# A change to a kernel

A Trainium2 kernel in Tile. Each change is traced through the code before it is run; then its result is given, and at the end why.

## The inputs

From the reference program:

~~~python
D_MODEL = 2048
BATCH = 1
SEQ = 256
DEPTH = 1
P_DIM = 256
EPS = 1e-6
NEG = -1e30
BRANCH_WIDTH = 2048
N_BRANCH = 3
A_INNER = BRANCH_WIDTH
A_HEAD_DIM = 64
A_HEADS = A_INNER // A_HEAD_DIM
A_GROUPS = 8
A_STATE = 128
A_CONV = 4
A_CONV_CH = A_INNER + 2 * A_GROUPS * A_STATE
A_CHUNK = 128
B_HEADS = 16
B_KV_HEADS = 4
B_HEAD_DIM = BRANCH_WIDTH // B_HEADS
B_KV_DIM = B_KV_HEADS * B_HEAD_DIM
CMP_LEN = 32
CMP_STRIDE = 16
CMP_HIDDEN = 256
SEL_LEN = 64
SEL_TOPK = 16
SEL_LOCAL = 2
WINDOW = 512
Q_BLOCK = 128
C_HEADS = 8
C_HEAD_DIM = BRANCH_WIDTH // C_HEADS
C_CHUNK = 128
ROPE_BASE = 10000.0
IN_SIZES = (
    A_INNER, A_INNER, A_GROUPS * A_STATE, A_GROUPS * A_STATE, A_HEADS,
    BRANCH_WIDTH, B_KV_DIM, B_KV_DIM, B_KV_DIM, B_KV_DIM, B_KV_DIM, B_KV_DIM, 3 * B_HEADS, BRANCH_WIDTH,
    BRANCH_WIDTH, BRANCH_WIDTH, BRANCH_WIDTH, BRANCH_WIDTH,
    N_BRANCH * D_MODEL,
)
IN_DIM = sum(IN_SIZES)
kernel_name = 'hybrid_ssd_nsa_retention_block'
~~~

The reference program's inputs, by name, type and shape:

~~~text
x: float32 [1, 256, 2048]
p: float32 [1, 1, 256, 256]
norm_pre: float32 [1, 2048]
norm_post: float32 [1, 2048]
w_in: float32 [1, 2048, 27728]
conv_w: float32 [1, 4, 4096]
conv_b: float32 [1, 4096]
dt_bias: float32 [1, 32]
a_log: float32 [1, 32]
d_skip: float32 [1, 32]
ssm_norm: float32 [1, 2048]
cmp_pe: float32 [1, 2, 32, 128]
cmp_w1: float32 [1, 2, 4096, 256]
cmp_w2: float32 [1, 2, 256, 128]
ret_norm: float32 [1, 2048]
w_branch: float32 [1, 3, 2048, 2048]
w_out: float32 [1, 2048, 2048]
ple_proj: float32 [1, 256, 2048]
ple_gate: float32 [1, 2048, 2048]
ple_norm: float32 [1, 2048]
~~~

## The kernel

This version passes the check below. Parts that the changes do not touch are left out, as marked.

~~~python
from contextlib import ExitStack
import numpy as np
import concourse.bass as bass
import concourse.tile as tile
from concourse import mybir
F32 = mybir.dt.float32
F32R = mybir.dt.float32r
AF = mybir.ActivationFunctionType
ALU = mybir.AluOpType
AX = mybir.AxisListType
P = 128
D = 2048
KT = D // P
T = 256
EPS = 1e-6
NEG = -1e30
CH = 512
OFF = dict(xa=0, za=2048, ba=4096, ca=5120, dta=6144, q=6176, kc=8224, vc=8736, ks=9248, vs=9760,
           kw=10272, vw=10784, gb=11296, zb=11344, qc=13392, kcc=15440, vcc=17488, zc=19536, gm=21584)
def plan():
    s = []
    def add(kind, n):
        s.extend(((kind, n), j) for j in range(4))
    def mix(a, b):
        for j in range(4):
            s.append((a, j))
            s.append((b, j))
    for kind, cnt in (("ba", 2), ("ca", 2), ("xa", 4), ("za", 4)):
        for n in range(cnt):
            add(kind, n)
            if kind == "ba" and n == 0:
                s.append((("sm", 0), 0))
    add("gmA", 0)
    for n in range(4):
        if n < 3:
            add("gmA", n + 1)
        add("wA", n)
    add("kc", 0)
    add("vc", 0)
    mix(("ks", 0), ("cmp", 0))
    mix(("vs", 0), ("cmp", 1))
    add("kw", 0)
    add("vw", 0)
    for n in range(4):
        add("q", n)
        add("zb", n)
    add("gmB", 0)
    add("qc", 0)
    for n in range(4):
        if n < 3:
            add("gmB", n + 1)
        add("wB", n)
    for n in range(4):
        if n:
            add("qc", n)
        add("kcc", n)
        add("vcc", n)
    for n in range(4):
        add("zc", n)
    for n in range(4):
        add("gmC", n)
    for n in range(4):
        add("wC", n)
    for n in range(4):
        add("wo", n)
    s.append((("pp", 0), 0))
    s.append((("pp", 0), 1))
    for n in range(4):
        add("pg", n)
    return s
class K:
    pass
def build(ctx, tc, I, out, LA=3, SA=2, HB=4, WARM=9):
    nc = tc.nc
    ST = plan()
    NP = len(ST)
    SM = ST.index((("sm", 0), 0))
    const = ctx.enter_context(tc.tile_pool(name="const", bufs=1))
    big = ctx.enter_context(tc.tile_pool(name="big", bufs=1))
    stream = ctx.enter_context(tc.tile_pool(name="stream", bufs=1))
    work = ctx.enter_context(tc.tile_pool(name="work", bufs=1))
    psum = ctx.enter_context(tc.tile_pool(name="psum", bufs=1, space=bass.MemoryType.PSUM))
    _n = [0]
    def nm(x):
        _n[0] += 1
        return f"{x}_{_n[0]}"
    def W(tag, shape, bufs=2, dt=F32):
        return work.tile(shape, dt, name=nm(tag), tag=tag, bufs=bufs)
    def BIG(tag, shape, dt=F32):
        return big.tile(shape, dt, name=nm(tag), tag=tag, bufs=1)
    def PS(tag, shape, bufs):
        return psum.tile(shape, F32, name=nm(tag), tag=tag, bufs=bufs)
    def mmbank():
        return PS("mm", [P, CH], 4)
    def tpbank(shape):
        return PS("tp", shape, 2)
    def bgbank(shape):
        return PS("bg", shape, 2)
    nodep = mybir.DependencyInfo(mybir.DependencyClass.NoSync, mybir.DependencyReason.DATA)
    class Chain:
        def __init__(self):
            self.last = None
        def mm(self, o, lhsT, rhs, start, stop):
            i = nc.tensor.matmul(o, lhsT, rhs, start=start, stop=stop)
            ins = getattr(i, "ins", i)
            if self.last is not None:
                tc.add_manual_dep(ins, self.last, nodep, reason="accumulation groups of a bank in order")
            self.last = ins.name
    def mm1(o, lhsT, rhs):
        nc.tensor.matmul(o, lhsT, rhs, start=True, stop=True)
    cst = const.tile([P, I["cst"].shape[1]], F32, name="cst")
    vec = const.tile([P, I["vec"].shape[1]], F32, name="vec")
    npre = const.tile([P, KT], F32, name="npre")
    nc.scalar.dma_start(npre, I["npre"])
    CP = K()
    o = 0
    for n, shp in CST:
        w = int(np.prod(shp))
        ap = cst[:, o:o + w]
        if len(shp) == 2:
            ap = ap.rearrange("p (a b) -> p a b", a=shp[0])
        setattr(CP, n, ap)
        o += w
    V = K()
    o = 0
    for n, shp in VEC:
        w = int(np.prod(shp))
        ap = vec[:, o:o + w]
        if len(shp) == 2:
            ap = ap.rearrange("p (a b) -> p a b", a=shp[0])
        elif len(shp) == 3:
            ap = ap.rearrange("p (a b c) -> p a b c", a=shp[0], b=shp[1])
        setattr(V, n, ap)
        o += w
    ident = CP.ident
    mhalf = const.tile([P, 1], F32, name="mhalf")
    nc.vector.memset(mhalf, -0.5)
    ones = const.tile([P, 1], F32, name="ones")
    nc.vector.memset(ones, 1.0)
    ld = const.tile([P, 1], F32, name="ld")
    nc.scalar.activation(ld, ones, AF.Copy)
    def rsqrt(dst, src, n):
        w = src.shape[-1]
        t = W("rs", [P, w], 2)
        nc.vector.tensor_scalar(t, src, 1.0 / n, EPS, ALU.mult, ALU.add)
        nc.gpsimd.tensor_tensor(out=dst, in0=t, in1=mhalf.to_broadcast([P, w]), op=ALU.pow)
    def tr(dst, src, k=P):
        nc.tensor.transpose(dst, src, ident[0:k, 0:k])
    raw = {}
    spl = {}
    def load(s):
        if ST[s][0][0] == "sm":
            raw[s] = stream.tile([P, KT, 80], F32, name=nm("raw"), tag="raw", bufs=3)
            nc.sync.dma_start(raw[s], I["ws"])
            return
        raw[s] = stream.tile([P, 4 * CH], F32, name=nm("raw"), tag="raw", bufs=3)
        if s < 4:
            return
        nc.sync.dma_start(raw[s], I["wst"][s if s < SM else s - 1])
    def split(s):
        if ST[s][0][0] == "sm":
            hi, lo = BIG("mg", [P, 2, KT, 80], F32R), None
            hi, lo = hi[:, 0], hi[:, 1]
            nc.scalar.activation(hi, raw[s], AF.Copy)
            nc.vector.tensor_sub(lo, raw[s], hi.bitcast(F32))
            spl[s] = (hi, lo)
            del raw[s]
            return
        hs, ls = [], []
        for h in range(2):
            hi = stream.tile([P, 2 * CH], F32R, name=nm("hi"), tag="hi", bufs=HB)
            lo = stream.tile([P, 2 * CH], F32R, name=nm("lo"), tag="lo", bufs=HB)
            hs.append(hi)
            ls.append(lo)
            if s >= 4:
                r = raw[s][:, h * 2 * CH:(h + 1) * 2 * CH]
                nc.scalar.activation(hi, r, AF.Copy)
                nc.vector.tensor_sub(lo, r, hi.bitcast(F32))
        spl[s] = (hs, ls)
        if s >= 4:
            del raw[s]
    xh = BIG("xh", [P, KT, T], F32R)
    xl = BIG("xl", [P, KT, T], F32R)
    xtr = BIG("yh", [P, KT, T])
    xsq = BIG("yl", [P, KT, T])
    ssq = BIG("y", [P, 2, T])
    wz = W("u1", [P, CH], 2, mybir.dt.bfloat16)
    nc.vector.memset(wz, 0.0)
    wps = bgbank([P, CH])
    for i in range(WARM):
        nc.tensor.matmul(wps, wz[:, 0:P], wz, start=True, stop=True)
    def first(q):
        load(q)
        step = 1 if q == 0 else 2
        for k in range(0, 4, step):
            kk = slice(4 * q + k, 4 * q + k + step)
            nc.sync.dma_start(xtr[:, kk, :], I["xT"][:, kk, :])
            nc.sync.dma_start(raw[q][:, k * CH:(k + step) * CH], I["wst"][q][:, k * CH:(k + step) * CH])
    def first_split(q):
        split(q)
        hs, ls = spl[q]
        for k in range(4):
            kk = 4 * q + k
            nc.scalar.activation(xh[:, kk, :], xtr[:, kk, :], AF.Copy, scale=npre[:, kk:kk + 1])
            nc.vector.scalar_tensor_tensor(xl[:, kk, :], xtr[:, kk, :], npre[:, kk:kk + 1], xh[:, kk, :].bitcast(F32),
                                           ALU.mult, ALU.subtract)
            r = raw[q][:, k * CH:(k + 1) * CH]
            hi = hs[k // 2][:, (k % 2) * CH:(k % 2 + 1) * CH]
            nc.scalar.activation(hi, r, AF.Copy)
            nc.vector.tensor_sub(ls[k // 2][:, (k % 2) * CH:(k % 2 + 1) * CH], r, hi.bitcast(F32))
        del raw[q]
    rstd = const.tile([P, 2], F32, name="rstd")
    rsc = const.tile([P, 2], F32, name="rsc")
    qsc = const.tile([P, 2, 8], F32, name="qsc")
    ksc = const.tile([P, 2, 8], F32, name="ksc")
    selr = const.tile([P, 32], F32R, name="selr")
    def stats():
        for k in range(0, KT, 2):
            nc.scalar.activation(xsq[:, k:k + 2, :], xtr[:, k:k + 2, :], AF.Square)
            if k == 0:
                continue
            nc.gpsimd.tensor_tensor(out=ssq, in0=xsq[:, 0:2, :] if k == 2 else ssq, in1=xsq[:, k:k + 2, :], op=ALU.add)
        ps = bgbank([P, 2])
        ch = Chain()
        for t in range(2):
            for i in range(2):
                ch.mm(ps[:, t:t + 1], ssq[:, i, t * P:(t + 1) * P], ones, i == 0, i == 1)
        rsqrt(rstd, ps, D)
        nc.vector.tensor_scalar_mul(rsc, rstd, 128.0 ** -0.5)
        for t in range(2):
            nc.vector.tensor_scalar_mul(qsc[:, t, :], CP.xi[:, t, :], rk[t])
            nc.vector.tensor_scalar_mul(ksc[:, t, :], CP.gneg[:, t, :], rk[t])
        nc.scalar.activation(selr, CP.sel, AF.Copy)
    rk = [rstd[:, t:t + 1] for t in range(2)]
    sg = const.tile([P, 2, 48], F32, name="sg")
    dt = const.tile([P, 2, 32], F32, name="dt")
    a = const.tile([P, 2, 2, 32], F32, name="a")
    acs = const.tile([P, 2, 32], F32, name="acs")
    acsT = const.tile([P, 2, P], F32R, name="acsT")
    nc.vector.memset(acsT.bitcast(F32), 0.0)
    dend = const.tile([P, 32], F32, name="dend")
    eacs = const.tile([P, 32], F32, name="eacs")
    def small(wsh, wsl):
        ps = mmbank()
        for k in range(KT):
            for i, (x_, w_) in enumerate(((xh, wsh), (xh, wsl), (xl, wsh))):
                nc.tensor.matmul(ps[0:80, 0:T], w_[:, k, :], x_[:, k, :], start=(k == 0 and i == 0),
                                 stop=(k == KT - 1 and i == 2))
        sT = W("u1", [80, T], 2)
        nc.scalar.activation(sT, ps[0:80, 0:T], AF.Copy)
        pst = tpbank([P, 2, 80])
        for t in range(2):
            tr(pst[:, t, :], sT[:, t * P:(t + 1) * P], 80)
        pss = [pst[:, t, :] for t in range(2)]
        v = W("dtv", [P, 2, 32], 1)
        for t in range(2):
            nc.vector.scalar_tensor_tensor(v[:, t, :], pss[t][:, 0:32], rk[t], V.dtb, ALU.mult, ALU.add)
            nc.scalar.activation(sg[:, t, :], pss[t][:, 32:80], AF.Sigmoid, scale=rk[t])
# ... lines 259 to 276 left out
        for t in range(2):
            for i in range(2):
                nc.vector.scalar_tensor_tensor(a[:, t, i, :], ea, -1.0, dt[:, t, :], ALU.mult, ALU.mult)
        ps = bgbank([P, 3, 32])
        mm1(ps[:, 0, :], CP.tri, a[:, 0, 0, :])
        mm1(ps[:, 1, :], CP.tri, a[:, 1, 0, :])
# ... lines 283 to 285 left out
        nc.scalar.activation(eacs, ps[:, 1, :], AF.Exp)
        psT = bgbank([64, 2, P])
        for c in range(2):
            mm1(psT[:, c, :], a[:, c].rearrange("p i h -> p (i h)"), CP.tri)
        nc.scalar.activation(acsT[0:64], psT, AF.Copy)
        nc.vector.tensor_tensor(out=acsT[32:64], in0=psT[32:64], in1=acsT[32:64].bitcast(F32), op=ALU.subtract)
    S = K()
    S.ev = {}
    def evac_raw(ps, scale):
        r = W("ev", [P, CH], 4)
        nc.scalar.activation(r, ps, AF.Copy, scale=scale)
        return r
    def to_T(rows, pair):
        tp = tpbank([P, 2, T])
        for jj in range(2):
            for t in range(2):
                c0 = (2 * pair + jj) * P
                tr(tp[:, jj, t * P:(t + 1) * P], rows[t][:, c0:c0 + P])
        return tp
# ... lines 305 to 317 left out
    def bg_ba(n):
        if n == 0:
            S.BC = BIG("yl", [P, 16, T])
            S.misc = BIG("mg", [P, 2, D])
            S.y = BIG("y", [P, 2, D])
        conv([S.ev["ba", n, t] for t in range(2)], 16 + 4 * n, lambda pr: S.BC[:, 4 * n + 2 * pr:4 * n + 2 * pr + 2, :])
        tp = tpbank([P, 4, P])
        for g in range(4):
            tr(tp[:, g, :], S.BC[:, 4 * n + g, 0:P])
        S.Bn = S.misc[:, 1, 0:1024].rearrange("p (g n) -> p g n", g=8)
        nc.scalar.activation(S.Bn[:, 4 * n:4 * n + 4, :], tp, AF.Copy)
    def bg_ca(n):
        conv([S.ev["ca", n, t] for t in range(2)], 24 + 4 * n,
             lambda pr: S.BC[:, 8 + 4 * n + 2 * pr:8 + 4 * n + 2 * pr + 2, :])
        S.CB = S.misc[:, 0, :].rearrange("p (c g l) -> p c g l", c=2, g=8)
        for c in range(2):
            csl = slice(c * P, (c + 1) * P)
            ps = bgbank([P, 4, P])
            for g in range(4):
                mm1(ps[:, g, :], S.BC[:, 4 * n + g, csl], S.BC[:, 8 + 4 * n + g, csl])
            nc.vector.tensor_tensor(out=S.CB[:, c, 4 * n:4 * n + 4, :], in0=ps,
                                    in1=CP.tri.unsqueeze(1).to_broadcast([P, 4, P]), op=ALU.mult)
    def bg_xa(n):
        xs = [W("u2", [P, 2, T], 2) for _ in range(2)]
        conv([S.ev["xa", n, t] for t in range(2)], 4 * n, lambda pr: xs[pr])
        hsl = slice(8 * n, 8 * n + 8)
        ysl = slice(n * CH, (n + 1) * CH)
        def bc(v):
            return v.unsqueeze(2).to_broadcast([P, 8, 64])
        xdt = []
        for c in range(2):
# ... lines 349 to 354 left out
            nc.vector.tensor_tensor(out=S.y[:, c, ysl].rearrange("p (h d) -> p h d", h=8), in0=tph,
                                    in1=bc(V.dsk[:, hsl]), op=ALU.mult)
            xdt.append(xd)
        xe = W("u3", [P, 8, 64], 4)
        nc.gpsimd.tensor_tensor(out=xe, in0=xdt[0], in1=bc(dend[:, hsl]), op=ALU.mult)
        st = bgbank([P, CH])
        for gi in range(2):
            mm1(st[:, gi * 256:(gi + 1) * 256], S.Bn[:, 2 * n + gi, :],
                xe.rearrange("p h d -> p (h d)")[:, gi * 256:(gi + 1) * 256])
        sts = W("u3", [P, CH], 4)
        nc.scalar.activation(sts, st, AF.Copy)
        yd = [bgbank([P, CH]) for _ in range(2)]
        for gi in range(2):
            g = 2 * n + gi
            M = [W("u5", [P, 4, P], 2) for _ in range(2)]
# ... lines 370 to 385 left out
        for c in range(2):
            nc.vector.tensor_tensor(out=S.y[:, c, ysl], in0=yd[c], in1=S.y[:, c, ysl], op=ALU.add)
        yo = bgbank([P, CH])
        for gi in range(2):
            mm1(yo[:, gi * 256:(gi + 1) * 256], S.BC[:, 8 + 2 * n + gi, P:2 * P], sts[:, gi * 256:(gi + 1) * 256])
        tmp = W("u6", [P, 8, 64], 2)
        nc.vector.tensor_tensor(out=tmp, in0=yo.rearrange("p (h d) -> p h d", h=8), in1=bc(eacs[:, hsl]), op=ALU.mult)
        nc.gpsimd.tensor_tensor(out=S.y[:, 1, ysl], in0=S.y[:, 1, ysl], in1=tmp.rearrange("p h d -> p (h d)"),
                                op=ALU.add)
    def ev_z(ps, n, t):
        sz = W("ev", [P, CH], 4)
        nc.scalar.activation(sz, ps, AF.Silu, scale=rk[t])
        ysl = S.y[:, t, n * CH:(n + 1) * CH]
        nc.vector.tensor_tensor(out=ysl, in0=ysl, in1=sz, op=ALU.mult)
    def put_T(tp, hi, lo, ct, gain):
        if gain is None:
            nc.scalar.activation(hi[:, ct:ct + 2, :], tp, AF.Copy)
            nc.vector.tensor_tensor(out=lo[:, ct:ct + 2, :], in0=tp, in1=hi[:, ct:ct + 2, :].bitcast(F32),
                                    op=ALU.subtract)
        else:
            for jj in range(2):
                c = ct + jj
                nc.scalar.activation(hi[:, c, :], tp[:, jj, :], AF.Copy, scale=gain[:, c:c + 1])
                nc.vector.scalar_tensor_tensor(lo[:, c, :], tp[:, jj, :], gain[:, c:c + 1], hi[:, c, :].bitcast(F32),
                                               ALU.mult, ALU.subtract)
    def bg_z(n, gain):
        if n == 0:
            S.yh = BIG("yh", [P, KT, T], F32R)
            S.yl = BIG("yl", [P, KT, T], F32R)
        for pr in range(2):
            tp = to_T([S.y[:, t, n * CH:(n + 1) * CH] for t in range(2)], pr)
            put_T(tp, S.yh, S.yl, 4 * n + 2 * pr, gain)
    def bg_zb(n):
        for pr in range(2):
            tp = to_T([S.ev["zb", n, t] for t in range(2)], pr)
            sl = slice(4 * n + 2 * pr, 4 * n + 2 * pr + 2)
            nc.vector.tensor_tensor(out=S.y[:, sl, :], in0=S.y[:, sl, :], in1=tp, op=ALU.mult)
        if n < 3:
            return
        S.yh = BIG("yh", [P, KT, T], F32R)
        S.yl = BIG("yl", [P, KT, T], F32R)
        for c in range(0, KT, 2):
            nc.scalar.activation(S.yh[:, c:c + 2, :], S.y[:, c:c + 2, :], AF.Copy)
            nc.vector.tensor_tensor(out=S.yl[:, c:c + 2, :], in0=S.y[:, c:c + 2, :],
                                    in1=S.yh[:, c:c + 2, :].bitcast(F32), op=ALU.subtract)
    def bg_za(n):
        if n == 0:
            S.ssA = W("ssA", [P, 2, 4], 1)
        for t in range(2):
            jk = W("u6", [P, CH], 2)
            nc.scalar.activation(jk, S.y[:, t, n * CH:(n + 1) * CH], AF.Square, accum_out=S.ssA[:, t, n:n + 1])
        bg_z(n, V.ssm)
        if n == 3:
            s2 = W("s2", [P, 2], 1)
            nc.vector.tensor_reduce(s2, S.ssA, AX.X, ALU.add)
            S.rA = const.tile([P, 2], F32, name="rA")
            rsqrt(S.rA, s2, D)
    def bg_k(kind):
        rows = [S.ev[kind, 0, t] for t in range(2)]
        if kind == "ks":
            S.k2 = BIG("yh", [P, 2, 4, 2, 272], F32R)
        for pr in range(2):
            tp = to_T(rows, pr)
            if kind in ("kc", "vc"):
                if pr == 0:
                    S.kcT = W("gate", [P, 4, T], 1)
                nc.scalar.activation(S.kcT[:, 2 * pr:2 * pr + 2, :], tp, AF.Copy)
            else:
                sl = slice(2 * pr, 2 * pr + 2)
                c0 = 0 if kind == "ks" else P
                hi, lo = (S.k2[:, i, sl, :, c0:c0 + P] for i in range(2))
                tpv = tp.rearrange("p g (c n) -> p g c n", c=2)
# ... lines 458 to 481 left out
    def bg_cmpout(i, ps):
        cs = W("u4", [P, 256], 2)
        nc.scalar.activation(cs[0:120, :], ps[0:120, 0:256], AF.Copy)
        hp = bgbank([P, 2, P])
        for kt in range(2):
            mm1(hp[:, kt, :], cs[0:120, kt * P:(kt + 1) * P], S.sid[0:120, :])
        hid = W("u5", [P, 2, P], 2)
        nc.scalar.activation(hid, hp, AF.Silu)
        op = bgbank([P, 4, P])
        ch = Chain()
        if i == 0:
            for kt in range(2):
                ch.mm(op[:, 0, :], S.w2[:, 0, kt, :], hid[:, kt, :], kt == 0, kt == 1)
            src = op[:, 0, :].rearrange("p (g n) -> p g n", g=4)[:, :, 0:16]
            hi, lo = (S.k2[:, i, :, 0, 256:272] for i in range(2))
            nc.scalar.activation(hi, src, AF.Copy)
            nc.vector.tensor_tensor(out=lo, in0=src, in1=hi.bitcast(F32), op=ALU.subtract)
            return
        h8 = []
        for kt in range(2):
            src = hid[:, kt, :].rearrange("p (g n) -> p g n", g=4)[:, :, 0:16]
            h8.append(W("u4", [P, 4, 8, 16], 2))
            nc.vector.tensor_copy(h8[kt], src.unsqueeze(2).to_broadcast([P, 4, 8, 16]))
        for g in range(4):
            for kt in range(2):
                ch.mm(op[:, g, :], h8[kt][:, g].rearrange("p r n -> p (r n)"), S.w2[:, 1, kt, :], kt == 0, kt == 1)
        S.vc2 = W("vc2", [P, 2, 4, P], 1, F32R)
        nc.scalar.activation(S.vc2[:, 0], op, AF.Copy)
        nc.vector.tensor_tensor(out=S.vc2[:, 1], in0=op, in1=S.vc2[:, 0].bitcast(F32), op=ALU.subtract)
        S.bd = [W("bd", [P, 4, P], 2, F32R) for _ in range(2)]
        for bd in S.bd:
            nc.gpsimd.memset(bd.bitcast(F32), 0.0)
# ... lines 514 to 589 left out
        def mix(t, prs, pcT):
            tsl = slice(t * P, (t + 1) * P)
            ob = bgbank([P, 4, P])
            och = Chain()
            for b in range(2):
                for kt in range(t + 1):
                    tp = tpbank([P, 4, P])
                    for r in range(4):
                        tr(tp[:, r, :], prs[r][:, b, kt * P:(kt + 1) * P])
                    ph = W("u1", [P, 4, P], 2, F32R)
                    pl = W("u2", [P, 4, P], 2, F32R)
                    nc.scalar.activation(ph, tp, AF.Copy)
                    nc.vector.tensor_tensor(out=pl, in0=tp, in1=ph.bitcast(F32), op=ALU.subtract)
                    for i, (a_, b_) in enumerate(((0, ph), (0, pl), (1, ph))):
                        och.mm(ob, S.v2[:, a_, b, kt, g * P:(g + 1) * P], b_, b == 0 and kt == 0 and i == 0, False)
            for i in range(2):
                och.mm(ob, S.vc2[:, i, g, :], pcT, False, i == 1)
            nc.scalar.activation(S.y[:, 4 * g:4 * g + 4, tsl], ob, AF.Copy)
# ... lines 608 to 611 left out
    def ev_rot(ps, kind, n, t):
# ... lines 613 to 617 left out
        for h in range(2):
            sc_ = tab[:, t, 2 * n + h:2 * n + h + 1]
            for dst, cs in ((t1, CP.cos), (t2, CP.sin)):
                nc.vector.scalar_tensor_tensor(dst[:, h], psv[:, h], sc_,
                                               cs[:, t, :].unsqueeze(1).to_broadcast([P, 2, P]), ALU.mult, ALU.mult)
        nc.gpsimd.tensor_tensor(out=rot[:, :, 0, :], in0=t1[:, :, 0, :], in1=t2[:, :, 1, :], op=ALU.subtract)
        nc.gpsimd.tensor_tensor(out=rot[:, :, 1, :], in0=t2[:, :, 0, :], in1=t1[:, :, 1, :], op=ALU.add)
        return rot
    def bg_vcc(n):
        if n == 0:
            S.y = BIG("y", [P, 2, D])
        for h in range(2):
            hd = 2 * n + h
            tt = []
            for kind in ("qc", "kcc"):
                rows = [S.ev[kind, n, t].rearrange("p h e d -> p (h e d)") for t in range(2)]
                tp = to_T(rows, h)
                x_ = W("u4" if kind == "qc" else "u5", [P, 2, T], 2)
                nc.scalar.activation(x_, tp, AF.Copy)
                tt.append(x_)
            qT, kT = tt
            sp = bgbank([P, 3, P])
            ch = Chain()
            for c in range(2):
                for d in range(2):
                    ch.mm(sp[:, 0:2, :] if c == 0 else sp[:, 2, :], kT[:, d, c * P:(c + 1) * P], qT[:, d, c * P:], d == 0,
                          d == 1)
            Sm = W("u6", [P, 3, P], 2)
# ... lines 646 to 650 left out
            nc.vector.tensor_tensor(out=S2[:, 1], in0=Sm, in1=S2[:, 0].bitcast(F32), op=ALU.subtract)
            v = [[x_[:, h * 256:(h + 1) * 256] for x_ in S.ev["vcc", n, t]] for t in range(2)]
            ob = bgbank([P, 2, 256])
            ch = Chain()
            for c, j, t in ((0, 0, 0), (1, 1, 0), (1, 2, 1)):
                for i, (a_, b_) in enumerate(((0, 0), (0, 1), (1, 0))):
                    ch.mm(ob[:, c, :], S2[:, a_, j, :], v[t][b_], i == 0 and t == 0, i == 2 and t == c)
            st6 = W("st6", [P, 2, 6], 2)
            mv = W("mv", [P, 2, 2], 2)
            rs = W("rs2", [P, 2], 2)
            for c in range(2):
                nc.vector.bn_stats(st6[:, c, :], ob[:, c, :])
                nc.vector.bn_aggr(mv[:, c, :], st6[:, c, :])
            rsqrt(rs, mv[:, :, 1], 1)
            for c in range(2):
                nc.vector.tensor_scalar(S.y[:, c, hd * 256:(hd + 1) * 256], ob[:, c, :], mv[:, c, 0:1], rs[:, c:c + 1],
                                        ALU.subtract, ALU.mult)
    def ev_w(ps, br, n, t):
        sl = slice(n * CH, (n + 1) * CH)
        g = S.gate[n][t]
        if br == "A":
            if n == 0 and t == 0:
                S.mg = BIG("mg", [P, 2, D])
            nc.vector.scalar_tensor_tensor(S.mg[:, t, sl], ps, S.rA[:, t:t + 1], g, ALU.mult, ALU.mult)
        else:
            tmp = W("u6", [P, CH], 2)
            nc.vector.tensor_tensor(out=tmp, in0=ps, in1=g, op=ALU.mult)
            nc.gpsimd.tensor_tensor(out=S.mg[:, t, sl], in0=S.mg[:, t, sl], in1=tmp, op=ALU.add)
    def ev_gm(ps, br, n, t):
        if t == 0:
            if n == 0:
                S.gate = {}
            if br == "C":
                if n == 0:
                    S.gC = BIG("y", [P, 2, D])
                S.gate[n] = [S.gC[:, i, n * CH:(n + 1) * CH] for i in range(2)]
            else:
                g = W("gate", [P, 2, CH], 1) if n % 2 else None
                S.gate[n] = [g[:, i, :] if g is not None else W("ev", [P, CH], 4) for i in range(2)]
        nc.scalar.activation(S.gate[n][t], ps, AF.Sigmoid, scale=rk[t])
    def bg_wC(n):
        if n == 0:
            S.mh = BIG("xh", [P, KT, T], F32R)
            S.ml = BIG("xl", [P, KT, T], F32R)
        for pr in range(2):
            tp = to_T([S.mg[:, t, n * CH:(n + 1) * CH] for t in range(2)], pr)
            put_T(tp, S.mh, S.ml, 4 * n + 2 * pr, None)
    def ev_wo(ps, n, t):
        if n == 0 and t == 0:
            S.x1 = BIG("mg", [P, 2, D])
            S.xr = BIG("y", [P, 2, D])
            for tt in range(2):
                nc.sync.dma_start(S.xr[:, tt, :], I["xn"][tt])
            S.gn = []
            for m in range(4):
                S.gn.append(W("u3", [P, CH], 4))
                nc.sync.dma_start(S.gn[m], I["npost"][:, m * CH:(m + 1) * CH])
            S.pT = W("u1", [P, 2, T], 2)
            nc.sync.dma_start(S.pT, I["pT"])
            S.ph = W("u4", [P, 2, T], 2, F32R)
            S.pl = W("u4", [P, 2, T], 2, F32R)
# ... lines 712 to 721 left out
        jk = W("u6", [P, CH], 2)
        nc.scalar.activation(jk, ps, AF.Square, accum_out=S.ss1[:, t, n:n + 1])
        nc.vector.tensor_tensor(out=S.x1[:, t, sl], in0=ps, in1=S.gn[n], op=ALU.mult)
        if n == 3:
            if t == 0:
                S.x1h = BIG("yh", [P, KT, T], F32R)
                S.x1l = BIG("yl", [P, KT, T], F32R)
            fin_x1(t)
    def tot(ss, t, dst):
        s = W("tot", [P, 1], 2)
        nc.vector.tensor_reduce(s, ss[:, t, :], AX.X, ALU.add)
        rsqrt(dst[:, t:t + 1], s, D)
    def fin_x1(t):
        tot(S.ss1, t, S.r1)
# ... lines 736 to 746 left out
        for n in range(4):
            sl = slice(n * CH, (n + 1) * CH)
            jk = W("u6", [P, CH], 2)
            nc.scalar.activation(jk, S.x1[:, t, sl], AF.Square, accum_out=S.ss2[:, t, n:n + 1])
        tot(S.ss2, t, S.r2)
    def mm_pp(j, hs, ls):
        if j == 0:
            S.e = BIG("xh", [P, 2, D])
            S.ge = S.e
        S.pn = BIG("xl", [P, D])
        nc.sync.dma_start(S.pn, I["plen"])
        for nn in range(2):
            n = 2 * j + nn
            for t in range(2):
                ps = mmbank()
                tsl = slice(t * P, (t + 1) * P)
                for k in range(2):
                    wh = hs[nn][:, k * CH:(k + 1) * CH]
                    wl = ls[nn][:, k * CH:(k + 1) * CH]
                    for i, (x_, w_) in enumerate(((S.ph, wh), (S.ph, wl), (S.pl, wh))):
                        nc.tensor.matmul(ps, x_[:, k, tsl], w_, start=(k == 0 and i == 0), stop=(k == 1 and i == 2))
                nc.scalar.activation(S.e[:, t, n * CH:(n + 1) * CH], ps, AF.Copy)
    def ev_pg(ps, n, t, half=None):
        c0, w = (n * CH, CH) if half is None else (n * CH + half * 256, 256)
        sl = slice(c0, c0 + w)
        g = W("ev", [P, w], 4)
        nc.scalar.activation(g, ps, AF.Sigmoid, scale=S.r2[:, t:t + 1])
        nc.vector.tensor_tensor(out=g, in0=g, in1=S.e[:, t, sl], op=ALU.mult)
        jk = W("u6", [P, w], 2)
        col = n if half is None else n + half
        nc.scalar.activation(jk, g, AF.Square, accum_out=S.ss3[:, t, col:col + 1])
        nc.vector.tensor_tensor(out=S.ge[:, t, sl], in0=g, in1=S.pn[:, sl], op=ALU.mult)
        if n < 3 or half == 0:
            return
        tot(S.ss3, t, S.r3)
        ot = out[t * P:(t + 1) * P]
        for c0, c1 in ((1408, 1728), (1728, 2048)):
            nc.scalar.activation(S.ge[:, t, c0:c1], S.ge[:, t, c0:c1], AF.Copy, scale=S.r3[:, t:t + 1])
            nc.gpsimd.tensor_tensor(out=S.ge[:, t, c0:c1], in0=S.ge[:, t, c0:c1], in1=S.x1[:, t, c0:c1], op=ALU.add)
        for c0, c1 in ((0, 704), (704, 1408)):
            nc.vector.scalar_tensor_tensor(S.ge[:, t, c0:c1], S.ge[:, t, c0:c1], S.r3[:, t:t + 1], S.x1[:, t, c0:c1],
                                           ALU.mult, ALU.add)
            nc.sync.dma_start(ot[:, c0:c1], S.ge[:, t, c0:c1])
        nc.scalar.dma_start(ot[:, 1408:2048], S.ge[:, t, 1408:2048])
    def evac(ch, ps, t):
        kind, n = ch
        if kind in ("ba", "ca", "xa", "kc", "vc", "ks", "kw"):
            S.ev[kind, n, t] = evac_raw(ps, rk[t])
        elif kind == "vcc":
            hi, lo = (W("ev", [P, CH], 4, F32R) for _ in range(2))
            nc.scalar.activation(hi, ps, AF.Copy, scale=rk[t])
            nc.vector.scalar_tensor_tensor(lo, ps, rk[t], hi.bitcast(F32), ALU.mult, ALU.subtract)
            S.ev[kind, n, t] = hi, lo
        elif kind == "q":
            S.ev[kind, n, t] = evac_raw(ps, rsc[:, t:t + 1])
        elif kind in ("vs", "vw"):
            if kind == "vs" and t == 0:
                S.v2 = BIG("yl", [P, 2, 2, 2, CH], F32R)
            b = 0 if kind == "vs" else 1
            hi = S.v2[:, 0, b, t, :]
            nc.scalar.activation(hi, ps, AF.Copy, scale=rk[t])
            nc.vector.scalar_tensor_tensor(S.v2[:, 1, b, t, :], ps, rk[t], hi.bitcast(F32), ALU.mult, ALU.subtract)
        elif kind in ("qc", "kcc"):
            S.ev[kind, n, t] = ev_rot(ps, kind, n, t)
        elif kind == "zb":
            S.ev[kind, n, t] = W("ev", [P, CH], 4)
            nc.scalar.activation(S.ev[kind, n, t], ps, AF.Silu, scale=rk[t])
        elif kind in ("za", "zc"):
            ev_z(ps, n, t)
        elif kind[:2] == "gm":
            ev_gm(ps, kind[2], n, t)
        elif kind in ("wA", "wB", "wC"):
            ev_w(ps, kind[1], n, t)
        elif kind == "wo":
            ev_wo(ps, n, t)
        elif kind == "pg":
            ev_pg(ps, n, t)
    def after(ch):
        kind, n = ch
        f = {"ba": lambda: bg_ba(n), "ca": lambda: bg_ca(n), "xa": lambda: bg_xa(n), "za": lambda: bg_za(n),
             "kc": lambda: bg_cmpin(0), "vc": lambda: bg_cmpin(1), "ks": lambda: bg_k("ks"), "kw": lambda: bg_k("kw"),
             "q": lambda: bg_q(n), "zb": lambda: bg_zb(n), "vcc": lambda: bg_vcc(n),
             "zc": lambda: bg_z(n, V.ret), "wC": lambda: bg_wC(n)}.get(kind)
        if f:
            f()
    def lhs(kind):
        if kind in ("wA", "wB", "wC"):
            return S.yh, S.yl
        if kind == "wo":
            return S.mh, S.ml
        if kind == "pg":
            return S.x1h, S.x1l
        return xh, xl
    acc = {}
    def mm_part(ch, j, t, hs, ls, half=None):
        H, L = lhs(ch[0])
        key = (ch, t, half)
        if j == 0:
            acc[key] = mmbank() if half is None else bgbank([P, 256])
        ps = acc[key]
        tsl = slice(t * P, (t + 1) * P)
        c0, c1 = (0, CH) if half is None else (half * 256, half * 256 + 256)
        for k in range(4):
            wh, wl = (w[k // 2][:, (k % 2) * CH + c0:(k % 2) * CH + c1] for w in (hs, ls))
            kk = 4 * j + k
            nc.tensor.matmul(ps, H[:, kk, tsl], wh, start=(kk == 0), stop=False)
            nc.tensor.matmul(ps, H[:, kk, tsl], wl, start=False, stop=False)
            nc.tensor.matmul(ps, L[:, kk, tsl], wh, start=False, stop=(kk == KT - 1))
        if j == 3:
            if half is None:
                evac(ch, ps, t)
            else:
                ev_pg(ps, ch[1], t, half)
            del acc[key]
    cacc = {}
    def mm_cmp(i, j, hs, ls):
        if j == 0:
            cacc[i] = bgbank([P, CH])
        ps = cacc[i]
        for l8 in range(8):
            l = 8 * j + l8
            for q, w_ in enumerate((hs, ls)):
                nc.tensor.matmul(ps[0:120, 0:256], S.blk[i][:, l, :], w_[l8 // 4][:, (l8 % 4) * 256:(l8 % 4 + 1) * 256],
                                 start=(l == 0 and q == 0), stop=(l == 31 and q == 1))
        if j == 3:
            bg_cmpout(i, ps)
    for q in range(4):
        first(q)
    nc.sync.dma_start(cst, I["cst"])
    nc.sync.dma_start(vec, I["vec"])
    done = [4, 4]
    pend = []
    def ahead(s):
        while done[0] <= min(s + LA, NP - 1):
            load(done[0])
            done[0] += 1
            while done[1] <= min(s + SA, done[0] - 1):
                split(done[1])
                done[1] += 1
        while done[1] <= min(s + SA, NP - 1):
            split(done[1])
            done[1] += 1
    def flush():
        while pend:
            after(pend.pop(0))
    s = 0
    while s < NP:
        ch, j = ST[s]
        two = (ch == ("wo", 3) and j == 2) or (ch == ("pg", 0) and j == 0) or (ch == ("pg", 3) and j == 2)
        if s < 4:
            first_split(s)
            if s == 1:
                stats()
        ahead(s)
        if ch[0] == "cmp":
            flush()
            mm_cmp(ch[1], j, *spl[s])
        elif ch[0] == "sm":
            flush()
            small(*spl[s])
        elif ch[0] == "pp":
            mm_pp(j, *spl[s])
        elif two:
            ahead(s + 1)
            with tc.manual_schedule(engines={nc.tensor.engine}) if ch == ("pg", 3) else ExitStack():
                for t, half in ((0, None), (1, 0), (1, 1)) if ch == ("pg", 3) else ((0, None), (1, None)):
                    mm_part(ch, j, t, *spl[s], half)
                    flush()
                    mm_part(ch, j + 1, t, *spl[s + 1], half)
            del spl[s]
            s += 1
            j += 1
        else:
            for t, half in ((0, None), (1, 0), (1, 1)) if ch == ("pg", 3) else ((0, None), (1, None)):
                mm_part(ch, j, t, *spl[s], half)
                flush()
        del spl[s]
        if j == 3:
            pend.append(ch)
        s += 1
CST = [("ident", (P,)), ("tri", (P,)), ("stri", (P,)), ("cos", (2, P)), ("sin", (2, P)),
       ("causal", (P,)), ("cadd", (2, 16)), ("cmul", (2, 16)), ("xi", (2, 8)), ("gneg", (2, 8)), ("sel", (32,))]
VEC = [("ssm", (16,)), ("ret", (16,)), ("cw", (32, 4)), ("cb", (32,)), ("dtb", (32,)), ("alog", (32,)),
       ("dsk", (32,)), ("pe", (2, 32))]
_lg = np.log1p(-np.exp2(-5.0 - np.arange(8)))
def constants():
    i = np.arange(P)
    c = {}
    c["ident"] = np.eye(P)
    c["tri"] = i[:, None] <= i[None, :]
    c["stri"] = i[:, None] > i[None, :]
    inv = np.float32(10000.0) ** (-np.arange(0, 256, 2, dtype=np.float32) / np.float32(256))
    pos = np.arange(T, dtype=np.float32)
    ang = (pos[:, None] * inv[None, :]).astype(np.float32)
    c["cos"] = np.cos(ang).reshape(2, P, P).transpose(1, 0, 2)
    c["sin"] = np.sin(ang).reshape(2, P, P).transpose(1, 0, 2)
    tt = np.arange(T).reshape(2, P).T
    c["causal"] = np.where(i[None, :] <= i[:, None], 0.0, NEG)
    n = np.arange(16)
    ok = (n * 16 + 31)[None, None, :] <= tt[:, :, None]
    c["cadd"] = np.where(ok, 0.0, NEG)
    c["cmul"] = ok
    c["xi"] = np.exp(_lg * (tt[:, :, None] + 1.0))
    c["sel"] = (i[:, None] % 32 == np.arange(32)[None, :]) & (i[:, None] < 64)
    c["gneg"] = np.exp(-_lg * (tt[:, :, None] + 1.0)) / 16.0
    return np.ascontiguousarray(
        np.concatenate([np.asarray(c[k], np.float64).reshape(P, -1) for k, _ in CST], 1).astype(np.float32))
def stacked_identity():
    sid = np.zeros((P, P))
    for g in range(4):
        for n in range(15):
            sid[g * 15 + n, g * 32 + n] = sid[60 + g * 15 + n, g * 32 + n] = 1
    return sid.astype(np.float32)
def layout(inputs):
    f = {k: np.asarray(v) for k, v in inputs.items()}
    w_in = f["w_in"][0]
    def cols(x):
        return x.reshape(-1, P).T
    def rep(x):
        return np.broadcast_to(x[None, :], (P, x.shape[0]))
    def block(w):
        return w.reshape(4, 4, P, CH).transpose(0, 2, 1, 3).reshape(4, P, 4 * CH)
    def chunk(kind, n):
        sl = slice(n * CH, (n + 1) * CH)
        if kind[:2] == "gm":
            o = OFF["gm"] + D * "ABC".index(kind[2]) + n * CH
            return w_in[:, o:o + CH]
        if kind in ("wA", "wB", "wC"):
            return f["w_branch"][0, "ABC".index(kind[1])][:, sl]
        if kind == "wo":
            return f["w_out"][0][:, sl]
        if kind == "pg":
            return f["ple_gate"][0][:, sl]
        o = OFF[kind] + n * CH
        w = w_in[:, o:o + CH]
        if kind in ("qc", "kcc"):
            w = w.reshape(D, 2, P, 2).transpose(0, 1, 3, 2).reshape(D, CH)
        return w
    ST = plan()
    ST.remove((("sm", 0), 0))
    wst = np.empty((len(ST), P, 4 * CH), np.float32)
    cache = {}
    for s, (ch, j) in enumerate(ST):
        if ch[0] == "cmp":
            w = f["cmp_w1"][0, ch[1]].reshape(4, 8, P, 256)[j]
            wst[s] = w.transpose(1, 0, 2).reshape(P, 2048)
        elif ch[0] == "pp":
            w = f["ple_proj"][0][:, j * 1024:(j + 1) * 1024].reshape(2, P, 2, CH)
            wst[s] = w.transpose(1, 2, 0, 3).reshape(P, 2048)
        else:
            if ch not in cache:
                cache[ch] = block(chunk(*ch))
            wst[s] = cache[ch][j]
    ws = np.concatenate([w_in[:, OFF["dta"]:OFF["dta"] + 32], w_in[:, OFF["gb"]:OFF["gb"] + 48]], 1)
    v = {"ssm": cols(f["ssm_norm"][0]), "ret": cols(f["ret_norm"][0]),
         "cw": f["conv_w"][0].reshape(4, 32, P).transpose(2, 1, 0), "cb": cols(f["conv_b"][0]),
         "dtb": rep(f["dt_bias"][0]), "alog": rep(f["a_log"][0]), "dsk": rep(f["d_skip"][0]),
         "pe": f["cmp_pe"][0].transpose(2, 0, 1)}
    x = f["x"][0]
    return {
        "wst": wst,
        "ws": np.ascontiguousarray(ws.reshape(KT, P, 80).transpose(1, 0, 2)),
        "xT": np.ascontiguousarray(x.T.reshape(KT, P, T).transpose(1, 0, 2)),
        "xn": np.ascontiguousarray(x.reshape(2, P, D)),
        "pT": np.ascontiguousarray(f["p"][0, 0].T.reshape(2, P, T).transpose(1, 0, 2)),
        "npost": np.ascontiguousarray(rep(f["norm_post"][0])),
        "plen": np.ascontiguousarray(rep(f["ple_norm"][0])),
        "w2": np.ascontiguousarray(f["cmp_w2"][0].reshape(2, 2, P, P).transpose(2, 0, 1, 3)),
        "sid": stacked_identity(),
        "npre": np.ascontiguousarray(cols(f["norm_pre"][0])),
        "vec": np.ascontiguousarray(np.concatenate([v[k].reshape(P, -1) for k, _ in VEC], 1)),
        "cst": constants(),
    }
def kernel(**inputs):
    import concourse.bacc as bacc
    from concourse.bass_utils import run_bass_kernel_spmd
    arrays = layout(inputs)
    nc = bacc.Bacc("TRN2", target_bir_lowering=False, num_devices=1, dynamic_dma_scratch_size=2048)
    I = {n: nc.dram_tensor(n, a.shape, mybir.dt.from_np(a.dtype), kind="ExternalInput").ap() for n, a in arrays.items()}
    out = nc.dram_tensor("out_0_dram", (T, D), F32, kind="ExternalOutput").ap()
    with tile.TileContext(nc, schedule_with_timeline_sim=True) as tc:
        with ExitStack() as ctx:
            build(ctx, tc, I, out)
    r = run_bass_kernel_spmd(nc, [arrays], core_ids=[0])
    return r.results[0]["out_0_dram"].reshape(1, T, D)
~~~

## The check

Each version is built for the chip and then run in the instruction-level simulator with its race detector on. The run must end, and the outputs must be finite and agree with the reference within bounds. A version can fail by a data race, a semaphore race, a deadlock, NaN or inf, wrong values, a read of memory that it has not written, or a refusal by the build. The simulator fills memory that was never written with NaN and refuses most reads of bytes that still belong to an earlier tile. Tile gives a tile its slot at its first write; tiles of one tag take their slots in the order in which the code first writes them, while other ready work may be reordered; a deadlock over slots is found when the kernel is built.

## Change 1, to the kernel above

~~~diff
--- before.py
+++ after.py
@@ -20,7 +20,10 @@
 def plan():
     s = []
     def add(kind, n):
-        s.extend(((kind, n), j) for j in range(4))
+        for j in range(4):
+            s.append(((kind, n), j))
+            if (kind, n) == ("ba", 1) and j in (1, 2):
+                s.append((("xn", j - 1), 0))
     def mix(a, b):
         for j in range(4):
             s.append((a, j))
@@ -28,7 +31,7 @@
     for kind, cnt in (("ba", 2), ("ca", 2), ("xa", 4), ("za", 4)):
         for n in range(cnt):
             add(kind, n)
-            if kind == "ba" and n == 0:
+            if kind == "ba" and n == 1:
                 s.append((("sm", 0), 0))
     add("gmA", 0)
     for n in range(4):
@@ -74,7 +77,7 @@
     nc = tc.nc
     ST = plan()
     NP = len(ST)
-    SM = ST.index((("sm", 0), 0))
+    WI = [sum(c[0] not in ("sm", "xn") for c, _ in ST[:i]) for i in range(NP)]
     const = ctx.enter_context(tc.tile_pool(name="const", bufs=1))
     big = ctx.enter_context(tc.tile_pool(name="big", bufs=1))
     stream = ctx.enter_context(tc.tile_pool(name="stream", bufs=1))
@@ -148,6 +151,7 @@
         nc.tensor.transpose(dst, src, ident[0:k, 0:k])
     raw = {}
     spl = {}
+    dma = [None]
     def load(s):
         if ST[s][0][0] == "sm":
             raw[s] = stream.tile([P, KT, 80], F32, name=nm("raw"), tag="raw", bufs=3)
@@ -156,10 +160,21 @@
         raw[s] = stream.tile([P, 4 * CH], F32, name=nm("raw"), tag="raw", bufs=3)
         if s < 4:
             return
-        nc.sync.dma_start(raw[s], I["wst"][s if s < SM else s - 1])
+        dma[0] = nc.sync.dma_start(raw[s], I["xn"][ST[s][0][1]] if ST[s][0][0] == "xn" else I["wst"][WI[s]])
     def split(s):
+        if ST[s][0][0] == "xn":
+            t = ST[s][0][1]
+            nc.scalar.activation(xj, raw[s], AF.Square, accum_out=ssx[:, t:t + 1])
+            spl[s] = None
+            del raw[s]
+            if t == 1:
+                stats()
+                for ev in late:
+                    evac(*ev)
+                pend.append(("ba", 0))
+            return
         if ST[s][0][0] == "sm":
-            hi, lo = BIG("mg", [P, 2, KT, 80], F32R), None
+            hi, lo = BIG("yh", [P, 2, KT, 80], F32R), None
             hi, lo = hi[:, 0], hi[:, 1]
             nc.scalar.activation(hi, raw[s], AF.Copy)
             nc.vector.tensor_sub(lo, raw[s], hi.bitcast(F32))
@@ -182,8 +197,8 @@
     xh = BIG("xh", [P, KT, T], F32R)
     xl = BIG("xl", [P, KT, T], F32R)
     xtr = BIG("yh", [P, KT, T])
-    xsq = BIG("yl", [P, KT, T])
-    ssq = BIG("y", [P, 2, T])
+    xj = BIG("yl", [P, D])
+    ssx = const.tile([P, 2], F32, name="ssx")
     wz = W("u1", [P, CH], 2, mybir.dt.bfloat16)
     nc.vector.memset(wz, 0.0)
     wps = bgbank([P, CH])
@@ -215,17 +230,7 @@
     ksc = const.tile([P, 2, 8], F32, name="ksc")
     selr = const.tile([P, 32], F32R, name="selr")
     def stats():
-        for k in range(0, KT, 2):
-            nc.scalar.activation(xsq[:, k:k + 2, :], xtr[:, k:k + 2, :], AF.Square)
-            if k == 0:
-                continue
-            nc.gpsimd.tensor_tensor(out=ssq, in0=xsq[:, 0:2, :] if k == 2 else ssq, in1=xsq[:, k:k + 2, :], op=ALU.add)
-        ps = bgbank([P, 2])
-        ch = Chain()
-        for t in range(2):
-            for i in range(2):
-                ch.mm(ps[:, t:t + 1], ssq[:, i, t * P:(t + 1) * P], ones, i == 0, i == 1)
-        rsqrt(rstd, ps, D)
+        rsqrt(rstd, ssx, D)
         nc.vector.tensor_scalar_mul(rsc, rstd, 128.0 ** -0.5)
         for t in range(2):
             nc.vector.tensor_scalar_mul(qsc[:, t, :], CP.xi[:, t, :], rk[t])
@@ -838,6 +843,7 @@
             return S.x1h, S.x1l
         return xh, xl
     acc = {}
+    late = []
     def mm_part(ch, j, t, hs, ls, half=None):
         H, L = lhs(ch[0])
         key = (ch, t, half)
@@ -853,7 +859,9 @@
             nc.tensor.matmul(ps, H[:, kk, tsl], wl, start=False, stop=False)
             nc.tensor.matmul(ps, L[:, kk, tsl], wh, start=False, stop=(kk == KT - 1))
         if j == 3:
-            if half is None:
+            if ch == ("ba", 0):
+                late.append((ch, ps, t))
+            elif half is None:
                 evac(ch, ps, t)
             else:
                 ev_pg(ps, ch[1], t, half)
@@ -872,13 +880,15 @@
             bg_cmpout(i, ps)
     for q in range(4):
         first(q)
-    nc.sync.dma_start(cst, I["cst"])
-    nc.sync.dma_start(vec, I["vec"])
     done = [4, 4]
     pend = []
     def ahead(s):
         while done[0] <= min(s + LA, NP - 1):
             load(done[0])
+            if done[0] == 5:
+                with tc.issue_after(getattr(dma[0], "ins", dma[0])):
+                    nc.sync.dma_start(cst, I["cst"])
+                    nc.sync.dma_start(vec, I["vec"])
             done[0] += 1
             while done[1] <= min(s + SA, done[0] - 1):
                 split(done[1])
@@ -895,10 +905,10 @@
         two = (ch == ("wo", 3) and j == 2) or (ch == ("pg", 0) and j == 0) or (ch == ("pg", 3) and j == 2)
         if s < 4:
             first_split(s)
-            if s == 1:
-                stats()
         ahead(s)
-        if ch[0] == "cmp":
+        if ch[0] == "xn":
+            pass
+        elif ch[0] == "cmp":
             flush()
             mm_cmp(ch[1], j, *spl[s])
         elif ch[0] == "sm":
@@ -921,7 +931,7 @@
                 mm_part(ch, j, t, *spl[s], half)
                 flush()
         del spl[s]
-        if j == 3:
+        if j == 3 and ch != ("ba", 0):
             pend.append(ch)
         s += 1
 CST = [("ident", (P,)), ("tri", (P,)), ("stri", (P,)), ("cos", (2, P)), ("sin", (2, P)),
@@ -983,7 +993,7 @@
             w = w.reshape(D, 2, P, 2).transpose(0, 1, 3, 2).reshape(D, CH)
         return w
     ST = plan()
-    ST.remove((("sm", 0), 0))
+    ST = [c for c in ST if c[0][0] not in ("sm", "xn")]
     wst = np.empty((len(ST), P, 4 * CH), np.float32)
     cache = {}
     for s, (ch, j) in enumerate(ST):
~~~

### Trace

1. The diff, hunk by hunk.
- `plan.add`: inserts steps ("xn",0) and ("xn",1) after ("ba",1) j=1 and j=2.
- ("sm",0) moves from after ("ba",0) to after ("ba",1).
- `SM` becomes the table `WI`, an index into `wst`.
- `dma = [None]` is added.
- `load` fetches `I["xn"][t]` into tag "raw". `split` squares it into `xj`/`ssx`, then traces `stats()` and the late evacuations. The "sm" hi/lo tile moves from tag "mg" to "yh".
- `xsq` and `ssq` go. `xj` ("yl", [P,D]) and `ssx` ([P,2]) come.
- `stats` loses its squares, GpSimd adds and "bg" matmuls.
- `late` holds back the evacuation of ("ba",0), so two "mm" banks stay live.
- The `cst` and `vec` DMAs move behind load 5.
- The main loop skips "xn" and does not queue ("ba",0) at j=3.
- `layout` filters "sm" and "xn".

2. New plan: 0-3 ba0; 4 ba1 j0; 5 j1; 6 xn0; 7 j2; 8 xn1; 9 j3; 10 sm; 11-14 ca0; 15-18 ca1. WI[4]=4, WI[5]=5, WI[7]=6, WI[9]=7, WI[11]=8. The filtered `wst` holds ba1 at 4-7 and ca0 from 8, so the indices agree. `I["xn"][t]` is [128,2048], the shape of `raw[s]`.

3. Trace order, with LA=3 and SA=2.
- s=0: no load.
- s=1: load 4.
- s=2: load 5, cst, vec, split 4.
- s=3: load 6, split 5, and ba0 j3 goes to `late`.
- s=4: load 7, split 6.
- s=5: load 8, split 7.
- s=6: load 9, then split 8, which traces `stats()`, two evacuations and `pend=[ba0]`.
- s=7: load 10, split 9, `mm_part` t=0, and the flush traces `bg_ba(0)`.
- s=8: load 11, split 10 (sm).
- s=9: split 11, ba1 j3, both evacuations, `pend=[ba1]`.
- s=10: split 12, `bg_ba(1)`, `small`.

4. Writers before readers. `ssx[:,0]` is written at s=4 and `ssx[:,1]` directly before `rsqrt(rstd, ssx, D)`. Partition p of `xn[t]` is token 128t+p, the layout `rk[t]` had before. The first reader of `rk` is now inside `stats`, after `rsqrt`, and the evacuations follow it. `cst` and `vec` are loaded at s=2; the first traced read of either is `CP.xi` at s=6. `late` and `pend` exist before `ahead` first runs. `accum_out` on an ACT Square into an fp32 SBUF column is a legal accumulator output, and each column gets one instruction. The removed `stats` lines take with them waits on `xtr`, `xsq`, `ssq` and one "bg" bank.

5. "mm" banks, 4 slots. ba0 holds two from s=0, and ba1 takes two at s=4. ca0 needs two at s=11 and `small` one at s=10. Does freeing ba0's banks need a fifth? The evacuations need `rstd`, which needs load 8 and so a "raw" slot. Those slots free through splits 5, 6 and 7. With HB=4, split n takes the slots of split n-2. Split 7 needs those of split 4 (split 6 takes none), which are freed by ba1 j0 on banks 3 and 4. No fifth bank is involved, so this chain completes.

6. The sync queue with 3 "raw" slots: raw 3 waits for `first_split(0)`, load 4 for raw 1, load 5 for raw 2. `issue_after` only puts cst and vec behind load 5, and no split before split 8 reads `cst`. No cycle forms there.

7. One-slot tags. "yl": `xj` is last accessed at split 8, and `S.BC` is first written in `bg_ba(0)` after that. "mg": `S.misc` is now the first tile. "yh": `xtr` is last read in `first_split(3)`, then the sm tile is written at split 10, needing 2·16·80·4 = 10240 B of a 16384 B slot. `small` releases it long before `bg_z(0)`. No tag grows, and `ssx` adds 8 B of data per partition, padded to 32 B.

8. Tag "ev", 4 slots. Tiles in write order: ba0 t0 and t1 (s=6), ba1 t0 and t1 (s=9), ca0 t0 and t1 (s=14). `to_T` in `bg_ba(0)` frees the first two, and it needs only `ident` and a "tp" bank. The "ev" tiles of ca0 therefore find slots.

9. The bodies of `conv` (305-317) and the middle of `small` (259-276, 283-285) are left out, so their work tags are not checked.

10. The new order is `bg_ba(0)`, `bg_ba(1)`, `small`; the old order had `small` between the two. Can `small` and `bg_ba` wait on each other? The printed `bg_ba` reads `S.ev`, `S.BC` and `ident`, none of which `small` writes. `small` writes `sg`, `dt`, `a`, `acsT` and `eacs`, whose printed readers outside `small`, where there are any, come in `bg_xa` or later. Its "tp" tile follows those of `bg_ba(1)`, the last of which is drained by the ACT copy into `S.Bn`. Its "mm" bank is the fifth in write order and takes one that ba0 released. Its `sT` is the second printed "u1" tile after `wz`.

11. Can the fixed per-engine order hold ACT? The sm split (s=8) waits on `xtr`'s release and load 10, both independent of later work. Split 9 needs the hi/lo slots of split 5, freed by ba1 j1. Split 11 needs those of split 7, freed by ba1 j2 at s=7. That matmul group is traced around `bg_ba(0)`, whose transposes need the late evacuations from s=6, which ACT has before split 11. Split 12 needs the slots of split 9, freed at s=9. Each of these waits points to earlier-traced work.

12. PSUM contents. The ba0 banks sit unread from s=3 to s=6 while ba1 starts groups with `start=(kk == 0)`. The Trainium skill, PSUM — Partial Sum Buffer, says such a matmul clears bits only in the bank that holds its output, and not data. ba1's tiles are [P,512] fp32 in their own banks, and ba0's groups are complete, so the sums stand.

13. The two Squares both write all of `xj`. This write-after-write is on one tile, which Tile tracks. Nothing reads `xj`; its release depends only on those writes.

14. No fault was found in the printed lines. The riskiest new access is the delayed `evac(*ev)` on ba0's banks, with all four "mm" slots held. It is closed by `stats()` standing directly before it in `split(8)`, and by step 5, where load 8 needs no further bank. The remaining risk is a slot cycle through tags in the omitted `conv` and `small` lines. The version is expected to pass.

Verdict before the run: it passes the check (chance of passing: 80 in 100).

### Result

The version passed the check.

## Why change 1 passed

A near version deadlocked:

~~~text
DeadlockException: Deadlock detected!
Tile mg_66_490 (needed by I-491, InstActivation from kernel.py::179) is waiting for a slot of tag 'mg' of pool 'big' (bufs=1); all of that tag's slots are held by mg_58_438.
Tile raw_102_711 (needed by I-712, InstDMACopy from kernel.py::163) is waiting for a slot of tag 'raw' of pool 'stream' (bufs=3); all of that tag's slots are held by raw_52_415, raw_74_531, raw_95_675.
Tile hi_96_677 (needed by I-679, InstActivation from kernel.py::192) is waiting for a slot of tag 'hi' of pool 'stream' (bufs=4); all of that tag's slots are held by hi_68_495, hi_70_499, hi_75_533, hi_77_537.
[cut]
~~~

From that version to this one:

~~~diff
--- before.py
+++ after.py
@@ -175,5 +175,5 @@
             return
         if ST[s][0][0] == "sm":
-            hi, lo = BIG("mg", [P, 2, KT, 80], F32R), None
+            hi, lo = BIG("yh", [P, 2, KT, 80], F32R), None
             hi, lo = hi[:, 0], hi[:, 1]
             nc.scalar.activation(hi, raw[s], AF.Copy)
~~~

The fragile place is the one-slot tag of the "sm" hi/lo tile. Moving ("sm",0) behind ("ba",1) puts `bg_ba(0)` before the "sm" split in the code. `S.misc = BIG("mg", [P, 2, D])` is therefore first written earlier, by the copy into `S.Bn`. `S.misc` stays live through `bg_ca` and `bg_xa`. `bg_ca` writes `S.CB` into it and needs the "ca" matmuls. Their "mm" banks are first written after the bank of `small`, whose matmuls read the "sm" tile.

The line that keeps this right is `hi, lo = BIG("yh", [P, 2, KT, 80], F32R), None`. The earlier holder of "yh" is `xtr`. With the squares gone from `stats`, its last reader is `first_split(3)`. The tile needs 10240 B, less than the 16384 B of `xtr` on the same tag.

In the near version the tag is "mg". The message shows mg_66_490, the "sm" tile, waiting at line 179, the activation that writes `hi` in the diff above, for the slot held by mg_58_438, which is `S.misc`, the only earlier "mg" tile in the printed code. That slot frees only after work that comes behind the matmuls of `small`, and those matmuls need the waiting tile. The "raw" and "hi" waits likely queue behind this one. In the original kernel "mg" was safe because the "sm" split came before `bg_ba(0)`.

The rule comes from the check and the message: a bufs=1 tag is handed out in write order and freed after the holder's last access. The pass comes from the simulator; this version was not run on a chip here.

The trace in hindsight. One number in step 7 is false: the "yh" slot is not 16384 B, because a tag is sized to its largest tile and `S.k2` takes 2·4·2·272·4 = 17408 B. The conclusion that the tag does not grow stands. Step 7 decided it: "`S.misc` is now the first tile" of "mg", and the "sm" tile follows `xtr` on "yh" with 2·16·80·4 = 10240 B, which fits the slot. Step 3 gave the order that makes this matter, with `bg_ba(0)` at s=7 and split 10 at s=8. The trace did not say that keeping "mg" would close a cycle, and step 14 ranked the delayed evacuation as the riskiest access. Steps 9, 10 and 11 rested partly on the left-out `conv` and the middle of `small`. The pass settles that doubt for this build: no slot cycle runs through their tags.

To carry over. When a change reorders stages that share a bufs=1 tag, list the tag's tiles in their new first-write order. Check that no access of a holder depends on a tile that comes later on the same tag.
